# A change to a kernel

A Trainium2 kernel in raw Bass. Each change is traced through the code before it is run; then its result is given, and at the end why.

## The inputs

From the reference program:

~~~python
D_MODEL = 1024
BATCH = 1
SEQ = 256
DEPTH = 2
N_MEM = 256
N_MIXERS = 2
D_MIX = D_MODEL
ML_HEADS = 4
ML_HEAD_DIM = 192
ML_WIDTH = ML_HEADS * ML_HEAD_DIM
ML_CHUNK = 64
RG_WIDTH = 768
RG_BLOCKS = 8
RG_BLOCK_DIM = RG_WIDTH // RG_BLOCKS
RG_CONV = 4
RG_C = 8.0
XA_HEADS = 4
XA_HEAD_DIM = 64
XA_WIDTH = XA_HEADS * XA_HEAD_DIM
PEER_HEADS = 8
PEER_KEYS = 128
PEER_EXPERTS = PEER_KEYS * PEER_KEYS
PEER_HALF = 128
PEER_QDIM = 2 * PEER_HALF
PEER_TOPK = 16
PEER_TOK_BLOCK = 128
DN_ALPHA = (2 * DEPTH) ** 0.25
DN_BETA = (8 * DEPTH) ** -0.25
LN_EPS = 1e-5
N_A = (DEPTH + 1) // 2
N_B = DEPTH // 2
ML_IN = 4 * ML_WIDTH + 2 * ML_HEADS + XA_WIDTH
RG_IN = 2 * RG_WIDTH + XA_WIDTH
N_MIXERS_2 = 4
D_FF = 2816
EPS = 1e-6
S5_GROUP = 16
S5_GROUPS = D_MODEL // S5_GROUP
S5_STATE = 64
DT_MIN = 1e-3
DT_MAX = 1e-1
CONV_W = 31
GM_CHUNK = 128
GM_E = 2 * D_MODEL
GM_HEADS = 8
HEAD_DIM = 64
AT_HEADS = D_MODEL // HEAD_DIM
PATTERNS = ((128, 1), (512, 4), (2048, 16))
BLOCK = 128
def setup_inputs(seed=0):
    out = dict(first_inputs(seed))
    for name, value in second_inputs(seed + 1).items():
        if name != "x":
            out[name + "_2"] = value
    return out
def setup_inputs(seed=0):
    import zlib
    import numpy as np
    out = dict(_drawn_inputs(seed))
    spreads = {}
    factors = {'mlstm_norm_g': 8.0,
     'rglru_conv_b': 5.814,
     'rglru_b_a': 43.955,
     'rglru_b_x': 24.697,
     'peer_w_q': 5.595,
     'peer_subkeys': 5.583,
     'peer_u': 6.181,
     'peer_v': 5.592,
     's5_a_re_2': 200.0,
     's5_b_glu_2': 8.0,
     'cv_b_in_2': 8.0,
     'cv_dw_b_2': 5.117,
     'cv_ln_b_2': 8.0,
     'cv_b_out_2': 6.207,
     's5_a_im_2': 26.712,
     's5_log_dt_2': 28.576,
     's5_b_re_2': 37.168,
     's5_b_im_2': 36.848,
     's5_c_re_2': 37.264,
     's5_c_im_2': 37.32}
    for name, (base, spread) in spreads.items():
        noise = np.random.default_rng([zlib.crc32(name.encode()), seed]).standard_normal(out[name].shape)
        drawn = base * np.exp(spread * noise) if base else spread * noise
        out[name] = __import__('jax').numpy.asarray(drawn.astype(out[name].dtype))
    for name, factor in factors.items():
        out[name] = (out[name] * factor).astype(out[name].dtype)
    return out
~~~

## The kernel

This version passes the check below. Parts that the changes do not touch are left out, as marked.

~~~python
from contextlib import ExitStack
import numpy as np
import concourse.bass as bass
from concourse import mybir
ACT = mybir.ActivationFunctionType
ALU = mybir.AluOpType
AX = mybir.AxisListType.X
F32 = mybir.dt.float32
F32R = mybir.dt.float32r
U32 = mybir.dt.uint32
P = 128
S = 256
TT = S // P
D = 1024
# ... lines 15 to 29 left out
PR_HEADS, PR_K = 8, 16
# ... lines 31 to 49 left out
        self.who, self.found, self.n = who, found, 0
    def step(self, label=None):
        self.n += 1
        if label is not None:
            self.found[label] = (self.who, self.n)
        return 1
def weight_plan(A):
    plan = []
    def columns(name, w, c0, n, p=P):
        plan.append((name, w.rearrange("(k p) n -> p k n", p=p)[:, :, c0:c0 + n], p, w.shape[0] // p, n))
    def rows(name, w, r0, k, p=P):
        plan.append((name, w[r0:r0 + k * p, :].rearrange("(k p) n -> p k n", p=p), p, k, w.shape[1]))
    def mix_out(i, p_main, k_main):
        w = A["w_out"][i]
        for c in range(k_main // 2):
            rows(f"wout{i}.{c}", w, 2 * c * p_main, 2, p_main)
        rows(f"wout{i}.x", w, k_main * p_main, 2)
# ... lines 67 to 72 left out
    def ffn(l, s):
# ... lines 74 to 76 left out
        for c in range(FF_T // 2):
            rows(f"w2.{l}{s}.{c}", A["ffn_w2_2"][l, s // 2], 256 * c, 2)
# ... lines 79 to 89 left out
    def inputs(t, a, b):
        for c in range(a, b):
            plan.append((f"r.xq{c}.{t}", w[2 * P * c:2 * P * c + 2 * P, RG_W:2 * RG_W + XA_W].rearrange("(k p) n -> p k n", p=P), P, 2, RG_W + XA_W))
    def gates(t, a, b):
        for c in range(a, b):
            plan.append((f"r.g{c}.{t}", w[2 * P * c:2 * P * c + 2 * P, 0:RG_W].rearrange("(k p) n -> p k n", p=P), P, 2, RG_W))
    def outputs(t):
        for c in range(4):
            rows(f"wout1.{t}.{c}", A["w_out"][1], 256 * c, 2)
# ... lines 99 to 102 left out
    plan.append(("r.ai", None, P, 4, 448))
# ... lines 104 to 113 left out
    for l in range(DEPTH):
        ffn(l, 0)
        if l == 0:
# ... lines 117 to 120 left out
            for c in range(4):
                rows(f"s.out{c}", A["s5_w_out_2"][0], 256 * c, 2)
        else:
# ... lines 124 to 126 left out
            for c in range(4):
                rows(f"c.out{c}", A["cv_w_out_2"][0], 256 * c, 2)
        ffn(l, 2)
    return plan
HOMES = ("wq0.4", "wq0.5", "wq1.4")
def slots_of(names, slots, start, fixed=()):
    at, last, fills = start, {}, {}
    place = {}
    for name in names:
# ... lines 136 to 147 left out
        fills[n] = fills.get(n, 0) + (name != "r.ai")
        place[name] = (n, fills[n], last.get(n))
# ... lines 150 to 154 left out
def row_plan(A):
    g = [("mnorm", A["mlstm_norm_g"][0])]
    for i in range(DEPTH):
        g += [(f"ln1g{i}", A["ln1_g"][i]), (f"ln1b{i}", A["ln1_b"][i]), (f"ln2g{i}", A["ln2_g"][i]), (f"ln2b{i}", A["ln2_b"][i])]
    for l in range(DEPTH):
        g += [(f"post{l}0", A["norm_post_2"][l, 0])]
        if l == 1:
            g += [("cvbout", A["cv_b_out_2"][0])]
# ... lines 163 to 168 stand in the diff
def build(nc, A, out, known):
    found = {}
    chunks = weight_plan(A)
    chunk_at = {c[0]: i for i, c in enumerate(chunks)}
    ring_at = slots_of([c[0] for c in chunks], RING, 0)
    hi_at = slots_of([c[0] for c in chunks if c[0][:3] in ("w1.", "w2.", "w3.") or c[0][:5] == "s.out"],
                     HI_SLOTS, 2, [("s.out0", 2)])
    rows_at = {r[0]: i for i, r in enumerate(row_plan(A))}
    ctx = ExitStack()
    with ctx:
        base = {}
        def sb(name, shape, dt=F32):
            base[name] = -(-nc.sbuf_base // 32) * 32
            return ctx.enter_context(nc.sbuf_tensor(name, shape, dt))
        def over(name, which, at, *shape):
            return nc.alloc_sbuf_tensor_at(name, [P, *shape], F32R, offset=base[which] + 4 * at)
        names = (["pe_steps", "act_steps", "dve_steps", "pool_steps", "params", "tokens", "memory", "stored"]
                 + [f"weights{i}" for i in range(RING)] + [f"rows{i}" for i in range(ROWS)]
                 + [f"u_rows{i}" for i in range(U_SLOTS)] + [f"v_rows{i}" for i in range(V_SLOTS)]
                 + ["s5_b", "s5_c", "gate_blocks", "scores_home", "rows_home"])
        sems = {n: ctx.enter_context(nc.semaphore(n)) for n in names}
        pe_steps, act_steps, dve_steps, pool_steps, params, tokens, memory, stored, s5_b, s5_c = (
            sems[n] for n in ("pe_steps", "act_steps", "dve_steps", "pool_steps", "params", "tokens", "memory", "stored", "s5_b", "s5_c"))
        def by(label):
            who, n = known[label] if known is not None else ("pe_steps", 1)
            return sems[who], n
        def count_of(label):
            return by(label)[1]
        def landed(name, label):
            n = found.get(("count", name), 0) + 16
            found[("count", name)] = n
            found[label] = (name, n)
            return 16
# ... lines 202 to 205 left out
        rowb = sb("rowb", [P, ROWS, D])
        k_mem = sb("k_mem", [P, DEPTH, 2, S])
        v_mem = sb("v_mem", [P, DEPTH, TT, XA_W])
        ident = sb("ident", [P, P])
# ... lines 210 to 234 left out
        TE = Steps("pe_steps", found)
        AC = Steps("act_steps", found)
        VE = Steps("dve_steps", found)
        PO = Steps("pool_steps", found)
        act, dve, pool, pe = nc.scalar, nc.vector, nc.gpsimd, nc.tensor
        engine_of = {"pe_steps": pe, "act_steps": act, "dve_steps": dve, "pool_steps": pool}
        tile_bank, last_in, banks, next_bank = {}, [None] * BANKS, list(range(BANKS)), [0]
        def open_tile(name):
            b = banks[next_bank[0]]
            if last_in[b] is not None:
                pe.wait_ge(*by("read " + last_in[b]))
            last_in[b], tile_bank[name], next_bank[0] = name, b, (next_bank[0] + 1) % len(banks)
            return ps[:, b, :]
# ... lines 248 to 250 left out
        def tile_of(e, name):
            engine_of[e.who].wait_ge(pe_steps, count_of("tile " + name))
            return ps[:, tile_bank[name], :]
        def chunk(name, e=None):
            _, _, p, k, n = chunks[chunk_at[name]]
            if name in HOMES:
                if e is not None:
                    engine_of[e.who].wait_ge(*by(f"chunk {name}"))
                return home_of(name)
            slot, fill, _ = ring_at[name]
            if e is not None:
                engine_of[e.who].wait_ge(sems[f"weights{slot}"], 16 * fill)
            return ring[0:p, slot, 0:k * n].rearrange("p (k n) -> p k n", k=k)
        def mm(o, l, r, first, last):
            return pe.matmul(o, l, r, start=first, stop=last)
# ... lines 266 to 272 left out
        def act_split(name):
# ... lines 274 to 277 left out
            act.wait_ge(sems[f"weights{slot}"], 16 * fill)
            act.copy(parts(name)[0], flat(name, ring, slot)).then_inc(act_steps, AC.step("hi " + name))
        def dve_split(name):
# ... lines 281 to 283 left out
            dve.wait_ge(sems[f"weights{slot}"], 16 * fill)
# ... lines 285 to 291 left out
            pe.wait_ge(dve_steps, count_of("lo " + b))
            h, r = hi_at[a][0], ring_at[a][0]
            assert (hi_at[b][0], ring_at[b][0]) == (h + 1, r + 1), (a, b)
            return hi_ring[:, h:h + 2, :], lo_ring[:, r:r + 2, :]
        def mm3(o, left, right, first, last):
            mm(o, left[0], right[0], first, False)
            mm(o, left[0], right[1], False, False)
# ... lines 299 to 304 stand in the diff
            for c in range(n_tiles // 2):
                o = open_tile(f"{name}.{c}")
                for k in range(2):
                    for t in range(TT):
                        i = pe.transpose(o[:, 256 * k + 128 * t:256 * k + 128 * t + 128],
                                         src(t, 2 * c + k), ident[:, :])
# ... lines 311 to 314 left out
        def pe_columns(name, w, rhs, m=P, k_tiles=KD):
            o = open_tile(name)
# ... lines 317 to 321 left out
        def pe_token_rows(name, w, lhs, n=256):
            o = open_tile(name)
# ... lines 324 to 329 left out
        def keep_active(o, n):
            eye = ident[:, :].bitcast(mybir.dt.bfloat16)
# ... lines 332 to 355 left out
        def pe_attention_scores(i, q, heads):
            pe.wait_ge(act_steps, count_of(f"xq{i} ready"))
            pe.wait_ge(act_steps, count_of(f"kv{i} ready"))
            for pair in range(len(heads) // 2):
                two = heads[2 * pair:2 * pair + 2]
                tiles = [open_tile(f"xs{i}.{h}") for h in two]
# ... lines 362 to 367 left out
        def pe_attention_turned(i, p_of):
            for h in range(XA_HEADS):
                pe.wait_ge(dve_steps, count_of(f"xp{i}.{h}"))
                o = open_tile(f"xpT{i}.{h}")
                for m in range(2):
                    for t in range(TT):
                        ins = pe.transpose(o[:, 256 * m + 128 * t:256 * m + 128 * t + 128],
                                           p_of(h)[:, t, 128 * m:128 * m + 128], ident[:, :])
                ins.then_inc(pe_steps, TE.step(f"tile xpT{i}.{h}"))
        def pe_attention_out(i, pT_of):
            for pair in range(2):
                for h in (2 * pair, 2 * pair + 1):
                    pe.wait_ge(act_steps, count_of(f"xpT{i}.{h} ready"))
                o = open_tile(f"xo{i}.{pair}")
# ... lines 382 to 418 left out
        def act_attention_turned(i, pT_of):
            for h in range(XA_HEADS):
                o = tile_of(AC, f"xpT{i}.{h}")
                act.copy(pT_of(h).rearrange("p a b -> p (a b)"), o).then_inc(act_steps, AC.step(f"xpT{i}.{h} ready"))
                found[f"read xpT{i}.{h}"] = (AC.who, AC.n)
        def act_attention_out(i, m0):
            for pair in range(2):
                o = tile_of(AC, f"xo{i}.{pair}")
                act.copy(mix_fm[:, m0 + pair, :], o[:, 0:256]).then_inc(act_steps, AC.step(f"read xo{i}.{pair}"))
# ... lines 428 to 431 left out
        def dve_ln_joined(t, rows):
            dve.tensor_tensor(x_tok[:, t, :], x_tok[:, t, :], rows, ALU.add).then_inc(dve_steps, VE.step())
        def dve_ln_sum(t, rows):
            dve.scalar_tensor_tensor(x_tok[:, t, :], x_tok[:, t, :], ALPHA, rows, ALU.mult, ALU.add).then_inc(dve_steps, VE.step())
# ... lines 436 to 438 left out
        def dve_ln_centred(t, g):
            dve.scalar_tensor_tensor(x_tok[:, t, :], x_tok[:, t, :], ln_ag[:, t, 0:1], row(g, VE), ALU.subtract, ALU.mult).then_inc(
                dve_steps, VE.step(f"row {g}"))
        def dve_ln_scaled(t, b, label):
            dve.scalar_tensor_tensor(x_tok[:, t, :], x_tok[:, t, :], ln_std[:, t:t + 1], row(b, VE), ALU.mult, ALU.add).then_inc(
# ... lines 444 to 495 left out
        def x_transposed(name, e, out_of, scale=None, func=None):
            for c in range(KD // 2):
# ... lines 498 to 501 left out
                if scale is None:
                    dst = out_of[:, 2 * c:2 * c + 2, :].rearrange("p a b -> p (a b)")
                    ins = act.copy(dst, o) if e is AC else dve.tensor_copy(dst, o)
                    ins.then_inc(sems[e.who], e.step(f"read {name}.{c}"))
                else:
                    for k in range(2):
# ... lines 508 to 512 left out
                        ins.then_inc(sems[e.who], e.step(f"read {name}.{c}"))
        def wait_transposed(e, name):
            for c in range(KD // 2):
                engine_of[e.who].wait_ge(*by(f"read {name}.{c}"))
# ... lines 517 to 521 left out
        def sp_inputs():
            nc.sync.dma_start(mem_tok, A["mem"][0].rearrange("(t p) d -> p t d", p=P)).then_inc(memory, landed("memory", "mem loaded"))
# ... lines 524 to 526 left out
        def sp_weights():
            for i, (name, src, p, k, n) in enumerate(chunks):
                if i == 2:
                    nc.sync.dma_start(x_tok[:, :, :], A["x"][0].rearrange("(t p) d -> p t d", p=P)).then_inc(tokens, landed("tokens", "x loaded"))
                    nc.sync.wait_ge(memory, count_of("mem loaded"))
# ... lines 532 to 534 left out
                if name == "wq0.5":
                    nc.sync.wait_ge(dve_steps, count_of("row mnorm"))
                if name == "wq1.4":
                    nc.sync.wait_ge(dve_steps, count_of("row ln2b0"))
                if name in HOMES:
                    home = "scores_home" if name == "wq0.4" else "rows_home"
                    for part in range(2):
                        nc.sync.dma_start(home_of(name)[:, part], src[:, 4 * part:4 * part + 4, :]).then_inc(sems[home], landed(home, f"chunk {name}"))
# ... lines 543 to 548 left out
                if name == "r.ai":
                    nc.sync.wait_ge(dve_steps, count_of("gate blocks cleared"))
                    for gate, w in enumerate((A["rglru_w_a"][0], A["rglru_w_x"][0])):
                        blocks = ring[:, slot, 896 * gate:896 * gate + 896].rearrange("p (a c) -> p a c", a=2)
                        for pair, pieces in ((blocks, GATE_PIECES), (gate_corners[:, 2 * gate:2 * gate + 2, :], GATE_CORNERS)):
                            for b, r0, r1, c0, c1, row_at, col_at in pieces:
                                nc.sync.dma_start(pair[row_at:row_at + r1 - r0, :, col_at:col_at + c1 - c0],
                                                  w[b::4, r0:r1, c0:c1].rearrange("g i j -> i g j")).then_inc(
                                    sems["gate_blocks"], landed("gate_blocks", "gate blocks loaded"))
                    continue
                nc.sync.dma_start(ring[0:p, slot, 0:k * n].rearrange("p (k n) -> p k n", k=k), src).then_inc(sems[f"weights{slot}"], landed(f"weights{slot}", f"chunk {name}"))
# ... lines 560 to 589 left out
        def act_param_loads(loads):
            for dst, src in loads:
                act.dma_start(dst, src).then_inc(params, landed("params", "params loaded"))
        gate_b = stat[:, 62:64]
        first_copy = stat[:, 37:38]
        def pool_setup():
            pool.memset(ident[:, :], 0.0).then_inc(pool_steps, PO.step())
# ... lines 597 to 599 left out
            pool.affine_select(out=ident[:, :], in_=ident[:, :], compare_op=ALU.not_equal, fill=1.0, base=0,
                                      pattern=[[-1, P]], channel_multiplier=1).then_inc(pool_steps, PO.step("ident"))
# ... lines 602 to 606 left out
        def dve_setup():
# ... lines 608 to 610 left out
            dve.wait_ge(params, count_of("params loaded"))
            dve.tensor_copy(st_s[64:96, :].rearrange("j (two p) -> j two p", two=2),
                                   st_dt[64:96, :].unsqueeze(2).to_broadcast([32, 2, 64])).then_inc(dve_steps, VE.step("log_dt spread"))
# ... lines 614 to 628 left out
        def pe_setup():
            pe.wait_ge(pool_steps, count_of("ident"))
            keep_active(acc[:, 3, :], 24)
            pe.wait_ge(memory, count_of("mem loaded"))
            pe_transposes("mem", lambda t, k: mem_tok[:, t, 128 * k:128 * k + 128])
        def pe_params():
            pe.wait_ge(dve_steps, count_of("log_dt spread"))
            pe.wait_ge(params, count_of("params loaded"))
# ... lines 637 to 641 left out
            pe.transpose(o[:, 448:496], st_r[0:48, :], ident[0:48, 0:48]).then_inc(pe_steps, TE.step("tile par"))
            o = open_tile("sd")
            pe.transpose(o[0:32, 0:32], st_d[0:32, :], ident[0:32, 0:32]).then_inc(pe_steps, TE.step("tile sd"))
# ... lines 645 to 656 left out
        def act_memory_keys(i):
            o = tile_of(AC, f"kv{i}.k")
            act.copy(k_mem[:, i, :, :].rearrange("p a b -> p (a b)"), o).then_inc(act_steps, AC.step(f"read kv{i}.k"))
        def act_memory_values(i):
            o = tile_of(AC, f"kv{i}.v")
            act.copy(v_mem[:, i, :, :].rearrange("p a b -> p (a b)"), o).then_inc(act_steps, AC.step(f"read kv{i}.v"))
# ... lines 663 to 758 left out
        def wait_transposed_n(e, name, n):
            for c in range(n // 2):
                engine_of[e.who].wait_ge(act_steps, count_of(f"read {name}.{c}"))
        def act_mlstm():
            o = tile_of(AC, "m.xq")
            act.copy(xq0.rearrange("p a b -> p (a b)"), o).then_inc(act_steps, AC.step("read m.xq"))
# ... lines 765 to 770 left out
            for c in (1, 3, 5):
                o = tile_of(AC, f"m.{c}")
                dst = (q_fm if c < 3 else kk_fm)[:, 2 * (c % 3):2 * (c % 3) + 2, :]
                act.copy(dst.rearrange("p a b -> p (a b)"), o).then_inc(act_steps, AC.step(f"read m.{c}"))
# ... lines 775 to 785 left out
            def gated_rows(cs):
                for c in cs:
                    o = tile_of(AC, f"my.{c}")
                    act.copy(mix_fm[:, 2 * c:2 * c + 2, :].rearrange("p a b -> p (a b)"), o).then_inc(act_steps, AC.step(f"read my.{c}"))
# ... lines 790 to 808 left out
        def dve_mlstm():
# ... lines 810 to 815 left out
            dve.tensor_copy(sel[0:4, :, :], ident[0:4, 0:4].unsqueeze(2).to_broadcast([4, ML_HEADS, P])).then_inc(dve_steps, VE.step("sel"))
# ... lines 817 to 894 left out
            g = row("mnorm", VE)[:, 0:ML_W]
            for t in range(TT):
                dve.tensor_tensor(h_tok[:, t, :], h_tok[:, t, :], g, ALU.mult).then_inc(dve_steps, VE.step("row mnorm"))
# ... lines 898 to 923 left out
        NJ = TT * PR_HEADS
        STEPS = DEPTH * NJ
# ... lines 926 to 934 left out
        def place_of(J):
            return J // NJ, J % NJ // PR_HEADS, J % PR_HEADS
# ... lines 937 to 948 left out
        def pe_head_of_tile(i, h, t):
            w = chunk(f"wq{i}.{h}", TE)
            wait_features(f"xp{i}", t)
            o = open_tile(f"pq{i}.{h}.{t}")
# ... lines 953 to 957 left out
            o = open_tile(f"ps{i}.{h}.{t}")
            scores(i, o, h, (t,)).then_inc(pe_steps, TE.step(f"tile ps{i}.{h}.{t}"))
        def pe_query(i, h, t, w):
            o = open_tile(f"pq{i}.{h}.{t}")
# ... lines 962 to 965 left out
        def pe_query_scores(i, h, t):
            pe.wait_ge(act_steps, count_of(f"read pq{i}.{h}.{t}"))
            o = open_tile(f"ps{i}.{h}.{t}")
            scores(i, o, h, (t,)).then_inc(pe_steps, TE.step(f"tile ps{i}.{h}.{t}"))
        def pe_first_heads(J, k):
# ... lines 971 to 974 left out
            def query_scores(h):
                pe.wait_ge(act_steps, count_of(f"read pq0.{h}"))
                o = open_tile(f"ps0.{h}")
# ... lines 978 to 1011 left out
        def pe_second_heads(J, k):
            for name, at, k_query, k_scores in HEADS:
# ... lines 1014 to 1024 left out
                    else:
                        pe_columns(f"pq1.{h}", w, x_fm)
                    if name not in ("2.0", "3.0", "4.0", "5.0"):
                        release(f"wq1.{head_chunk(name)}")
                elif k == k_scores and t:
                    pe_query_scores(1, h, int(t))
                elif k == k_scores:
# ... lines 1032 to 1037 stand in the diff
            pe_memory_values(1)
            pe_tokens("xp0", 1)
            pe_head_of_tile(0, 0, 1)
            release("wq0.0")
            for J in range(STEPS):
                i, t, h = place_of(J)
                if J and h == 0:
                    pe.wait_ge(dve_steps, count_of(f"u used {PR_K * J - 1}"))
                for k in range(PR_K):
# ... lines 1047 to 1052 stand in the diff
                        use_banks(0, 1, 2, 3)
                        last_in[0] = last_in[1] = "value rows"
                        pe_tokens("ffn00", 0)
                    if on_dve(J, k):
                        continue
                    g = PR_K * J + k
                    pe.wait_ge(act_steps, count_of(f"diag {J}.{k}"))
                    pe.wait_ge(sems[f"v_rows{g % V_SLOTS}"], 16 * (g // V_SLOTS + 1))
# ... lines 1061 to 1076 left out
        def act_recurrent(t, j):
# ... lines 1078 to 1082 left out
            elif j == 9:
                act.wait_ge(dve_steps, count_of(f"read r.x.{t}"))
                act.copy(xq_of(t), acc_half(t, 1)[:, 2 * P:4 * P].rearrange("p (a b) -> p a b", a=2)).then_inc(act_steps, AC.step(f"read r.q.{t}"))
# ... lines 1086 to 1096 left out
        def act_peers():
# ... lines 1098 to 1101 left out
            def read_head_of_tile(i, h, t):
                o = tile_of(AC, f"pq{i}.{h}.{t}")
                act.copy(qT[:, h % 2, :, tokens_of(t)], o[:, 0:256].rearrange("p (a n) -> p a n", a=2)).then_inc(act_steps, AC.step(f"read pq{i}.{h}.{t}"))
                o = tile_of(AC, f"ps{i}.{h}.{t}")
                act.copy(sc[:, t, 256 * h:256 * h + 256], o[:, 0:256]).then_inc(act_steps, AC.step(f"read ps{i}.{h}.{t}"))
# ... lines 1107 to 1116 left out
            def read_head(h, i=0):
                o = tile_of(AC, f"pq{i}.{h}")
                act.copy(qT[:, h % 2, :, :].rearrange("p a b -> p (a b)"), o).then_inc(act_steps, AC.step(f"read pq{i}.{h}"))
                o = tile_of(AC, f"ps{i}.{h}")
                act.copy(sc[:, :, 256 * h:256 * h + 256], o.rearrange("p (t n) -> p t n", t=TT)).then_inc(act_steps, AC.step(f"read ps{i}.{h}"))
# ... lines 1122 to 1127 left out
            for J in range(STEPS):
                b = J % 2
                for k in range(PR_K):
# ... lines 1131 to 1133 left out
                    if k == picks.start:
# ... lines 1135 to 1137 left out
                        if J == NJ + PR_HEADS + 2:
# ... lines 1139 to 1143 left out
                    act.activation(diag[:, k, :], ident[:, :], ACT.Copy, scale=coef[b][:, k:k + 1]).then_inc(act_steps, AC.step(f"diag {J}.{k}"))
                if J == 0:
                    read_head(2)
                    numerators(1)
                if J + 3 < PR_HEADS:
                    read_head(J + 3)
                    if J == 1:
# ... lines 1151 to 1156 stand in the diff
                    act_recurrent(ahead, J - PASS[ahead])
                if J > NJ or J < NJ:
                    read_second_heads(J)
                if J + 2 < STEPS:
                    numerators(J + 2)
                if J == STEPS - 4:
                    act.activation(x_tok[:, 1, :], x_tok[:, 1, :], ACT.Copy, scale=ALPHA).then_inc(act_steps, AC.step("x scaled"))
# ... lines 1164 to 1175 left out
        def dve_select(J):
# ... lines 1177 to 1186 left out
            dve.tensor_tensor(cand, sv[b][:, 0, :].unsqueeze(2).to_broadcast([P, PR_K, PR_K]),
                                     sv[b][:, 1, :].unsqueeze(1).to_broadcast([P, PR_K, PR_K]), ALU.add).then_inc(dve_steps, VE.step())
# ... lines 1189 to 1198 left out
            dve.tensor_tensor(eq, ab_f.rearrange("p a b -> p (a b)").unsqueeze(2).to_broadcast([P, 2 * PR_K, PR_K]),
                                     iota16[:, :].unsqueeze(1).to_broadcast([P, 2 * PR_K, PR_K]), ALU.is_equal).then_inc(dve_steps, VE.step())
            dve.wait_ge(dve_steps, VE.n)
            eq4 = eq.rearrange("p (a b) c -> p a b c", a=2)
            dve.tensor_tensor(eq4, eq4, si_f[b].unsqueeze(2).to_broadcast([P, 2, PR_K, PR_K]), ALU.mult).then_inc(dve_steps, VE.step())
# ... lines 1204 to 1212 left out
        def act_x_row(i, t):
# ... lines 1214 to 1221 left out
            for half in range(2):
                act.copy(x_row(i, t)[:, 512 * half:512 * half + 512], x_tok[:, t, 512 * half:512 * half + 512]).then_inc(act_steps, AC.step(f"x row {i}.{t}"))
        def dve_dots(J, k0, k1):
# ... lines 1225 to 1228 left out
            if k0 == 0 and h == 0:
                dve.wait_ge(act_steps, count_of(f"x row {i}.{t}"))
            for k in range(k0, k1):
                g = PR_K * J + k
                dve.wait_ge(sems[f"u_rows{g % U_SLOTS}"], 16 * (g // U_SLOTS + 1))
# ... lines 1234 to 1236 left out
        def dve_coef(J, k=0):
# ... lines 1238 to 1249 left out
        def dve_value_rows():
            J = STEPS - 1
            dve.wait_ge(act_steps, count_of("x scaled"))
            for k in range(DVE_FROM, PR_K):
                g = PR_K * J + k
                dve.wait_ge(sems[f"v_rows{g % V_SLOTS}"], 16 * (g // V_SLOTS + 1))
# ... lines 1256 to 1280 left out
        def dve_peers():
# ... lines 1282 to 1284 left out
            def between(J, at):
# ... lines 1286 to 1291 left out
                second = J - NJ - PR_HEADS
# ... lines 1293 to 1330 left out
        def pool_peers():
            def gather(J, k, ring_, sem_, slots, used, table):
# ... lines 1333 to 1335 left out
                pool.indirect_dma_start(ring_[:, g % slots, :], None, table,
                                                  bass.IndirectOffsetOnAxis(ix[J % 4][:, k:k + 1].bitcast(U32), 0),
                                                  element_offset=0).then_inc(sems[f"{sem_}{g % slots}"], landed(f"{sem_}{g % slots}", f"{sem_} {g}"))
            def values(J, k):
# ... lines 1340 to 1345 left out
                    return [at]
                if J == STEPS - 1:
                    first = PR_K * (J - 1)
                    if k < 4:
                        return [first + k]
                    return [first + 2 * k - 4, first + 2 * k - 3] if k < 12 else [first + k + 8]
# ... lines 1352 to 1364 stand in the diff
                    if J < STEPS:
                        gather(J, k, u_ring, "u_rows", U_SLOTS, "u", u_table)
                    for v in values(J, k):
                        gather(v // PR_K, v % PR_K, v_ring, "v_rows", V_SLOTS, "v", v_table)
        r_pad = area(23100, RG_K, P + RG_CONV - 1)
        r_l1 = area(23100, RG_K, P)
# ... lines 1371 to 1413 left out
        def pe_gate_pair(t, pair):
            if t == 0 and pair == 0:
                pe.wait_ge(sems["gate_blocks"], count_of("gate blocks loaded"))
            xc = xc_of(t)
            blocks = ring[:, ring_at["r.ai"][0], 0:4 * 448].rearrange("p (g c) -> p g c", g=4)
            tile = open_tile(f"r.ri{pair}.{t}")
# ... lines 1420 to 1437 left out
        def pe_tile_scores(t, side):
            pe.wait_ge(act_steps, count_of(f"read r.q.{t}"))
            pe.wait_ge(act_steps, count_of("kv1 ready"))
            o = open_tile(f"xs1.{t}.{side}")
            rows = slice(64 * side, 64 * side + 64)
            for pair in range(2):
                i = mm(o[:, 256 * pair:256 * pair + 256], xq_of(t)[rows, pair, :], k_mem[rows, 1, pair, :], True, True)
            i.then_inc(pe_steps, TE.step(f"tile xs1.{t}.{side}"))
        def pe_tile_turned(t):
            pe.wait_ge(dve_steps, count_of(f"shares {t}"))
            for pair in range(2):
                o = open_tile(f"xpT1.{t}.{pair}")
                for h in range(2):
                    for m in range(2):
                        i = pe.transpose(o[:, 256 * h + P * m:256 * h + P * m + P], share_of(2 * pair + h)[:, P * m:P * m + P], ident[:, :])
                i.then_inc(pe_steps, TE.step(f"tile xpT1.{t}.{pair}"))
        def pe_tile_attention(t):
            o = open_tile(f"xo1.{t}")
# ... lines 1456 to 1514 left out
        def act_tile_turned(t):
            for pair in range(2):
                o = tile_of(AC, f"xpT1.{t}.{pair}")
                act.copy(turned_of(t, pair), o).then_inc(act_steps, AC.step(f"read xpT1.{t}.{pair}"))
        def act_tile_attention(t):
            o = tile_of(AC, f"xo1.{t}")
            act.copy(mix_fm[:, RG_K:KD, tokens_of(t)], o[:, 0:2 * P].rearrange("p (a b) -> p a b", a=2)).then_inc(act_steps, AC.step(f"read xo1.{t}"))
# ... lines 1522 to 1620 left out
        def act_post(n, src, t, gain, ready, junk):
# ... lines 1622 to 1625 left out
            for half in range(2):
                if half:
                    act.wait_ge(dve_steps, count_of(f"gain {n}.{t}.1"))
                act.activation(junk[:, 512 * half:512 * half + 512], src(t, half), ACT.Square, accum_out=psq_of[:, t, half:half + 1]).then_inc(act_steps, AC.step(f"psq {n}.{t}.{half}"))
# ... lines 1630 to 1632 left out
        def dve_post(n, src, t, tmp, ready, last):
            g = row("post" + n[3:], VE)
            dve.wait_ge(*by(ready(t)))
            for half in (1, 0):
                if half == 0:
                    dve.wait_ge(act_steps, count_of(f"psq {n}.{t}.0"))
                dve.tensor_tensor(tmp[:, t, 512 * half:512 * half + 512], src(t, half), g[:, 512 * half:512 * half + 512], ALU.mult).then_inc(
# ... lines 1640 to 1662 left out
        def pe_tokens(n, t, warm=0):
# ... lines 1664 to 1667 left out
            if n[:3] == "mid":
                pe.wait_ge(dve_steps, count_of(f"hn {n}.{t}"))
                src = lambda k: hn[:, t, 128 * k:128 * k + 128]
            else:
                pe.wait_ge(dve_steps, count_of(f"x {n}.{t}"))
                src = lambda k: x_tile(t, k)
# ... lines 1674 to 1702 left out
        def act_plain(n, t):
            for half in range(2):
                o = tile_of(AC, f"{n}t.{t}.{half}")
                act.copy(x_fm[:, 4 * half:4 * half + 4, tokens_of(t)], o.rearrange("p (k n) -> p k n", k=4)).then_inc(
# ... lines 1707 to 1734 left out
        def dve_boundary(n, nxt, src, tmp, ready, first=None):
# ... lines 1736 to 1815 left out
        def act_ffn(l, s, nxt, after=()):
            n = f"ffn{l}{s}"
            names = ffn_chunks(l, s)
            def hidden(i):
                c, t = UNITS[i]
                o = tile_of(AC, f"{n}h.{i}")
                act.copy(a_hi[:, 2 * c:2 * c + 2, tokens_of(t)], o[:, 0:256].rearrange("p (f n) -> p f n", f=2)).then_inc(
# ... lines 1823 to 1841 left out
        def dve_ffn(l, s, nxt, after=()):
# ... lines 1843 to 1944 left out
        def pool_s5_loads():
            for n, name in enumerate(("s5_c_re_2", "s5_c_im_2")):
                for two in range(2):
                    pool.dma_start(c_raw[:, n, :, 64 * two:64 * two + 64],
                                            A[name][0].rearrange("(m g) h p -> (g h) m p", g=8)).then_inc(s5_c, landed("s5_c", "s5 c loaded"))
            for n, name in enumerate(("s5_b_re_2", "s5_b_im_2")):
                for two in range(2):
                    pool.dma_start(b_raw[64 * two:64 * two + 64, n, :, :],
                                            A[name][0].rearrange("(j two) p h -> two p j h", two=2)[two]).then_inc(s5_b, landed("s5_b", "s5 b loaded"))
        def pe_s5():
# ... lines 1955 to 1958 left out
            for c in range(1, 4):
# ... lines 1960 to 1962 left out
                if c < 3:
                    part = c - 1
                    pe.wait_ge(s5_c, count_of("s5 c loaded"))
# ... lines 1966 to 2035 left out
        def u4_rows(e, c):
            o = tile_of(e, f"s.u{c}")
            for m in range(S5_L):
                for q in range(4):
                    dst = u4[32 * m:32 * m + 32, 8 * c + q:8 * c + 8:4, :]
                    src = o[32 * q:32 * q + 32, :].rearrange("p (a c m) -> p m a c", a=2, m=S5_L)[:, m, :, :]
                    ins = act.copy(dst, src) if e is AC else dve.tensor_copy(dst, src)
                    ins.then_inc(sems[e.who], e.step(f"read s.u{c}"))
        def y_rows(l, q, half):
            dst = y_fm[32 * q:32 * q + 32, 4 * half:4 * half + 4, l::S5_L]
            src = y_lo[half][32 * l:32 * l + 32, q::4, :]
# ... lines 2047 to 2050 left out
        def act_s5_lags(g):
# ... lines 2052 to 2055 left out
            for m in range(S5_L):
                act.copy(tm[32 * m:32 * m + 32, g % 2, :, 32 * m:P], o[:, :, 0:P - 32 * m]).then_inc(act_steps, AC.step(f"read s.k{g}"))
        def act_s5_bbz(g):
            if g >= 2:
                act.wait_ge(pe_steps, count_of(f"tile s.k{g - 2}"))
            for part in range(2):
                for two in range(2):
                    r = slice(64 * two, 64 * two + 64)
                    dst = bbz[r, g % 2, part, :, :].rearrange("p q (m two h) -> p two q m h", m=S5_L, two=2)[:, two, :, :, :]
                    act.copy(dst, bbk[r, :, part, 4 * g:4 * g + 4, :].rearrange("p m j h -> p j m h")).then_inc(act_steps, AC.step(f"bbz {g}"))
        def act_s5_wb(g):
            if g >= 2:
                act.wait_ge(pe_steps, count_of(f"tile s.v{g - 2}"))
            for part in range(2):
                o = tile_of(AC, f"s.b{part}.{g}")
                act.copy(wb[:, g % 2, part, :, :].rearrange("p a b -> p (a b)"), o).then_inc(act_steps, AC.step(f"read s.b{part}.{g}"))
# ... lines 2072 to 2089 left out
        def act_s5():
# ... lines 2091 to 2125 left out
            def rows_y(half):
                act.wait_ge(act_steps, AC.n)
                act.wait_ge(pe_steps, count_of("s.y 5"))
                for q in range(S5_L - Y_ACT[half], S5_L):
                    for l in range(S5_L):
                        dst, src = y_rows(l, q, half)
                        act.copy(dst, src).then_inc(act_steps, AC.step(f"y act {half}"))
# ... lines 2133 to 2172 left out
        def pool_s5_ang(g):
            if g >= 2:
                pool.wait_ge(act_steps, count_of(f"cs {g - 2}"))
            pool.tensor_tensor(ang[g % 2], s5v(V_ANG4)[:, 4 * g:4 * g + 4].unsqueeze(2).to_broadcast([P, 4, S5_C]),
                               t_row[:, 0:S5_C].unsqueeze(1).to_broadcast([P, 4, S5_C]), ALU.mult).then_inc(pool_steps, PO.step(f"ang {g}"))
# ... lines 2178 to 2222 left out
        def c_power(eng, E, k, t1, t2):
            states = near_states if E is VE else of_states
            eng.tensor_tensor(t1, cpu[:, 0, :, :, :], states(V_AR[k]), ALU.mult).then_inc(sems[E.who], E.step())
            eng.tensor_tensor(t2, cpu[:, 0, :, :, :], states(V_AI[k]), ALU.mult).then_inc(sems[E.who], E.step())
            eng.wait_ge(sems[E.who], E.n)
            eng.tensor_tensor(cpu[:, k, 0, :, :], t1[:, 0, :, :], t2[:, 1, :, :], ALU.add).then_inc(sems[E.who], E.step())
            eng.tensor_tensor(cpu[:, k, 1, :, :], t1[:, 1, :, :], t2[:, 0, :, :], ALU.subtract).then_inc(sems[E.who], E.step())
            eng.wait_ge(sems[E.who], E.n)
        def dve_times(re_out, im_out, src, ar, ai):
            dve.tensor_tensor(d_tmp1, src, near_states(ar), ALU.mult).then_inc(dve_steps, VE.step())
            dve.tensor_tensor(d_tmp2, src, near_states(ai), ALU.mult).then_inc(dve_steps, VE.step())
# ... lines 2234 to 2237 left out
        def dve_s5_params():
# ... lines 2239 to 2270 left out
            dve.tensor_tensor(d_eye[0:32, :, :], ident[0:32, 0:32].unsqueeze(1).to_broadcast([32, 32, 32]),
                              col_s5[0:32, 96:128].unsqueeze(2).to_broadcast([32, 32, 32]), ALU.mult).then_inc(dve_steps, VE.step("d eye"))
# ... lines 2273 to 2310 left out
        def dve_s5():
            n = "mid01"
            dve_s5_params()
            dve.wait_ge(s5_b, count_of("s5 b loaded"))
# ... lines 2315 to 2347 left out
            for q in range(S5_L - Y_ACT[0]):
                for l in range(S5_L):
                    dst, src = y_rows(l, q, 0)
                    dve.tensor_copy(dst, src).then_inc(dve_steps, VE.step("y dve 0"))
            dve.wait_ge(act_steps, count_of("y gelu 3"))
            for q in range(S5_L - Y_ACT[1]):
                for l in range(S5_L):
                    dst, src = y_rows(l, q, 1)
                    dve.tensor_copy(dst, src).then_inc(dve_steps, VE.step("y dve 1"))
# ... lines 2357 to 2462 left out
        def act_conv():
            n = "mid11"
            act.wait_ge(pe_steps, count_of("acc ffn10.1"))
            for k in range(15):
                act.activation(c_diag[:, k, :], ident[:, :], ACT.Copy, scale=tap_of(PE_TAP, k)).then_inc(act_steps, AC.step(f"tap {k}"))
# ... lines 2468 to 2476 left out
            for k in range(15, CV_TAPS):
                act_products(len(POOL_TAPS), SHARED, min(k - 15, POOL_SHARE), min(k - 14, POOL_SHARE))
                act.wait_ge(pe_steps, count_of(f"tap used {k - 15}"))
                act.activation(c_diag[:, k % 15, :], ident[:, :], ACT.Copy, scale=tap_of(PE_TAP, k)).then_inc(act_steps, AC.step(f"tap {k}"))
# ... lines 2481 to 2489 left out
            act.sqrt(stat[:, 38:39], ident[:, 0:1]).then_inc(act_steps, AC.step())
# ... lines 2491 to 2493 left out
            act.activation(stat[:, 37:38], ident[:, 0:1], ACT.Silu).then_inc(act_steps, AC.step())
# ... lines 2495 to 2502 left out
        def dve_conv():
# ... lines 2504 to 2524 left out
            for f in DVE_TAPS:
                dve.wait_ge(dve_steps, count_of(f"read c.{f}"))
                at = 0
                for k, ahead in GATED_AT[f].items():
# ... lines 2529 to 2551 left out
            for t in range(TT):
                for half in range(2):
                    v = c_tile(t)[:, 4 * half:4 * half + 4, :]
                    dve.tensor_tensor(v, v, o[:, tokens_of(t)].unsqueeze(1).to_broadcast([P, 4, P]), ALU.subtract).then_inc(
# ... lines 2556 to 2561 left out
            for t in range(TT):
# ... lines 2563 to 2565 left out
                for half in range(2):
                    v = c_tile(t)[:, 4 * half:4 * half + 4, :]
                    dve.tensor_tensor(v, v, c_rstd[:, tokens_of(t)].unsqueeze(1).to_broadcast([P, 4, P]), ALU.mult).then_inc(
                        dve_steps, VE.step(f"normed c{t}.{half}"))
            for name in ffn_chunks(1, 2)[:2]:
                dve_split(name)
            def out_rows(t):
                dve.wait_ge(pe_steps, count_of(f"acc {n}.{t}"))
                dve.tensor_tensor(tmp_c[:, t, :], acc_rows(t), row("cvbout", VE), ALU.add).then_inc(dve_steps, VE.step(f"c out {t}"))
                dve.wait_ge(dve_steps, VE.n)
                found["row cvbout"] = (VE.who, VE.n)
# ... lines 2577 to 2582 stand in the diff
                name, src = plan[i]
                if i >= ROWS:
                    pool.wait_ge(dve_steps, count_of("row " + plan[i - ROWS][0]))
                w = src.shape[0]
                pool.dma_start(rowb[:, i % ROWS, 0:w], src.partition_broadcast(P)).then_inc(sems[f"rows{i % ROWS}"], landed(f"rows{i % ROWS}", f"row loaded {name}"))
        @block.tensor
        def _(_):
# ... lines 2590 to 2593 left out
            pe.wait_ge(tokens, count_of("x loaded"))
# ... lines 2595 to 2605 left out
        def _(_):
            loads = param_loads()
            act_param_loads(loads[:2])
            act.wait_ge(pool_steps, count_of("ident"))
            act.copy(first_copy, ident[:, 0:1]).then_inc(act_steps, AC.step())
# ... lines 2611 to 2649 left out
        def _(_):
            pool_setup()
            pool.wait_ge(pe_steps, count_of("tile kv0.k"))
            pool_rows(0, 3)
# ... lines 2654 to 2656 left out
            pool_rows(9, 12)
            pool_s5()
            pool_rows(12, 16)
            pool_conv()
        @block.sync
        def _(sync):
            sp_inputs()
            sp_weights()
            for t in range(TT):
                sync.wait_ge(dve_steps, count_of(f"x end.{t}"))
                sync.dma_start(out[0, P * t:P * t + P, :], x_tok[:, t, :]).then_inc(stored, landed("stored", "stored"))
# ... lines 2668 to 2675 left out
def kernel(**inputs):
    import concourse.bacc as bacc
    from concourse.bass_utils import run_bass_kernel_spmd
    def program(known):
        nc = bacc.Bacc("TRN2", target_bir_lowering=False, num_devices=1)
        A = {n: nc.dram_tensor(f"in_{n}", inputs[n].shape, F32, kind="ExternalInput").ap() for n in _INS}
# ... lines 2682 to 2688 left out
~~~

## The check

Each version is built for the chip and then run in the instruction-level simulator with its race detector on. The run must end, and the outputs must be finite and agree with the reference within bounds. A version can fail by a data race, a semaphore race, a deadlock, NaN or inf, wrong values, a read of memory that it has not written, or a refusal by the build. The simulator fills memory that was never written with NaN and refuses most reads of bytes that still belong to an earlier tile.

## Change 1, to the kernel above

~~~diff
--- before.py
+++ after.py
@@ -163,6 +163,7 @@
         g += [(f"post{l}1", A["norm_post_2"][l, 1]), (f"post{l}2", A["norm_post_2"][l, 2])]
     return g
 ROWS = 4
+SPREAD_AT = {5: 5, 3: 6, 4: 7, 6: 8, 7: 23, 8: 24}
 COL_PRE, COL_D, COL_GLU, COL_BIN, COL_DWB, COL_LNG, COL_LNB = 0, 48, 56, 64, 80, 88, 96
 COL_ROWS = 104
 RG_CB, RG_BA, RG_BX, RG_LAM = (RG_K * (RG_CONV + n) for n in range(4))
@@ -299,6 +300,9 @@
             return mm(o, left[1], right[0], False, last)
         def row(name, e):
             i = rows_at[name]
+            if i in SPREAD_AT:
+                engine_of[e.who].wait_ge(act_steps, count_of(f"read {name}.1"))
+                return rowb[:, i % ROWS, :]
             engine_of[e.who].wait_ge(sems[f"rows{i % ROWS}"], 16 * (i // ROWS + 1))
             return rowb[:, i % ROWS, :]
         def pe_transposes(name, src, n_tiles=KD):
@@ -1032,6 +1036,20 @@
                     pe.wait_ge(act_steps, count_of(f"read pq1.{h}"))
                     o = open_tile(f"ps1.{h}")
                     scores(1, o, h, range(TT)).then_inc(pe_steps, TE.step(f"tile ps1.{h}"))
+        def pe_row_spread(J, k):
+            for name, i in rows_at.items():
+                if SPREAD_AT.get(i) == J and k in (12, 13):
+                    if k == 12:
+                        pe.wait_ge(sems[f"rows{i % ROWS}"], 16 * (i // ROWS + 1))
+                    o = open_tile(f"{name}.{k - 12}")
+                    mm(o, ident[0:1, 0:1].to_broadcast([1, P]), rowb[0:1, i % ROWS, 512 * (k - 12):512 * (k - 12) + 512], True, True).then_inc(
+                        pe_steps, TE.step(f"tile {name}.{k - 12}"))
+        def act_row_spread(J):
+            for name, i in rows_at.items():
+                if SPREAD_AT.get(i) == J:
+                    for half in range(2):
+                        o = tile_of(AC, f"{name}.{half}")
+                        act.copy(rowb[:, i % ROWS, 512 * half:512 * half + 512], o).then_inc(act_steps, AC.step(f"read {name}.{half}"))
         def pe_peers():
             pe_head_of_tile(0, 1, 0)
             pe_memory_keys(1)
@@ -1047,6 +1065,7 @@
                     if J < PR_HEADS:
                         pe_first_heads(J, k)
                     pe_second_heads(J, k)
+                    pe_row_spread(J, k)
                     for ahead in range(TT):
                         pe_recurrent(ahead, J - PASS[ahead], k)
                     if J == STEPS - 1 and k == 0:
@@ -1151,6 +1170,7 @@
                         read_head_of_tile(0, 1, 1)
                     if J + 4 == PR_HEADS:
                         act_x_row(0, 1)
+                act_row_spread(J)
                 if J == NJ:
                     read_second_heads(J)
                 for ahead in range(TT):
@@ -1352,13 +1372,13 @@
                 return [at] if k >= 8 else []
             for J in range(STEPS + 1):
                 if J == 2:
-                    pool_rows(5, 7)
+                    pool_row_starts(5, 7)
                 if J == 5:
                     pool.wait_ge(pe_steps, count_of("used wq0.5"))
-                    pool_rows(3, 5)
-                if J == NJ + 7:
+                    pool_row_starts(3, 5)
+                if J == NJ + 6:
                     pool.wait_ge(pe_steps, count_of("used wq1.4"))
-                    pool_rows(7, 9)
+                    pool_row_starts(7, 9)
                 if J < STEPS:
                     pool.wait_ge(dve_steps, count_of(f"ix {J}"))
                 for k in range(PR_K):
@@ -2577,6 +2597,14 @@
             dve_boundary(n, "ffn12", out_half, area(0, TT, D), lambda t: f"c out {t}", out_rows)
         def out_half(t, half):
             return tmp_c[:, t, 512 * half:512 * half + 512]
+        def pool_row_starts(a, b):
+            plan = row_plan(A)
+            for i in range(a, b):
+                name, src = plan[i]
+                if i >= ROWS:
+                    pool.wait_ge(dve_steps, count_of("row " + plan[i - ROWS][0]))
+                pool.dma_start(rowb[0:1, i % ROWS, :], src.rearrange("(a n) -> a n", a=1)).then_inc(
+                    sems[f"rows{i % ROWS}"], landed(f"rows{i % ROWS}", f"row loaded {name}"))
         def pool_rows(a, b):
             plan = row_plan(A)
             for i in range(a, b):
~~~

### Trace

1. The hunks, in order.
 - `SPREAD_AT` maps row index to step: 5→5, 3→6, 4→7, 6→8, 7→23, 8→24.
 - `row` makes readers of those rows wait on `act_steps` for `read {name}.1` instead of on `rows{slot}`.
 - `pe_row_spread` opens two PSUM tiles at k = 12 and 13, with K=1 matmuls from `rowb[0:1]`. `act_row_spread` copies them into all 128 partitions of `rowb`.
 - `pe_peers` calls the first after `pe_second_heads`. The Act loop calls the second before both `read_second_heads` sites and before `act_recurrent`.
 - Pool calls `pool_row_starts` for (5,7), (3,5) and (7,9), the last at `NJ + 6` instead of `NJ + 7`.
 - `pool_row_starts` loads partition 0 only.

2. Indices. `row_plan` starts with mnorm = 0. Then come ln1g0 = 1, ln1b0 = 2, ln2g0 = 3, ln2b0 = 4, ln1g1 = 5, ln1b1 = 6, ln2g1 = 7, ln2b1 = 8. The three Pool ranges cover exactly 3 to 8, the keys of `SPREAD_AT`. `STEPS` is 2·16 = 32, so every key's step is reached. No row is loaded narrow and then read wide without a spread.

3. Semaphore counts. Row 5 is slot 1, and the PE wait is `16 * (5 // 4 + 1)` = 32, where row 1 gave 16. Row 3 is slot 3 and waits for 16. Row 4 is slot 0 and waits for 32. Row 6 is slot 2 and waits for 32. Row 7 is slot 3 and waits for 32. Row 8 is slot 0 and waits for 48. Each narrow DMA still adds 16 to the same semaphore, so row 9 on slot 1 still waits for 48. Each wait needs every increment so far, and Pool issues a slot's next row DMA only after its wait for the DVE label of the slot's old row, so no partial count of a later DMA can satisfy it. The counts agree.

4. Is the spread legal and correct? The stationary operand is `ident[0:1, 0:1].to_broadcast([1, P])`, one partition holding 1.0 read 128 times. The moving operand is 512 floats on partition 0. Both are F32 and start in partition 0. The output is 128 × 512 fp32, which is 2048 bytes, one bank, the limit the Trainium skill's PSUM page gives per matmul. With `start` True, it overwrites rather than accumulates. A product with 1.0 gives the row on each output partition. `ident` is ready from `pe_setup`. ScalarE may read PSUM and write SBUF, so the operands fit.

5. Can Act overwrite partition 0 while PE reads it? Half 0 writes columns 0 to 511 after `tile {name}.0`, whose increment sits on the matmul that read those columns. Half 1 does the same for 512 to 1023. The increment is attached to the engine instruction, so it marks completion. That hazard is closed.

6. Can Act overwrite an older row on partitions 1 to 127, which the narrow DMA no longer covers? Row 5 follows row 1: Pool waits for `row ln1g0`, PE waits for the DMA, and Act waits for PE. The chain orders the old DVE read before the Act write. Slots 3 and 0 also serve as the weight home. Pool waits for `used wq0.5` or `used wq1.4` before its DMA, so the same chain covers the home. SP's refill with wq1.4 waits for `row ln2b0`, a DVE read after the spread. Rows 9 to 12 wait for the DVE labels of rows 5 to 8.

7. Does a DVE reader see the whole row? `read {name}.1` is the second Act copy. Act increments are counted in queue order, and ScalarE is a strict FIFO by the Trainium skill's TensorE page. Reaching that number covers half 0 too.

8. Can DVE wait for a spread that itself needs DVE? Layer 0's tile 0 ends at J = 7. Rows 3 and 4 are spread at J = 6 and 7, both within the value sums for that tile. Rows 5 and 6 serve the layer 1 mixer, which comes later. Rows 7 and 8 are spread at 23 and 24, while tile 0 of layer 1 ends at 23. If DVE asked for ln2b1 before producing the coefficients of J = 24, a cycle would form. Act's special case is at `NJ + PR_HEADS + 2` = 26, which suggests the LN for that tile comes after 24. The lines of `between` are left out, so this stays unproved.

9. Does the earlier Pool wait stall? At pool J = 22 the wait `used wq1.4` precedes the u gathers of step 22 and whatever `values(22, k)` fetches. The release must come from PE before it needs those gathers. The `HEADS` table giving its step is left out. Printed lines show only that 4.0 does not release. Nothing printed puts the release too late.

10. Do PE and Act agree on tile order? Act reads the spread tiles before `read_second_heads(J)`. PE opens them at k = 12 and 13. If a second head has its query and scores both before k = 12 at J = 23 or 24, PE would wait for `read pq1.{h}` while Act waits for `tile {name}.0`, a cycle. At J = 5 to 8 there is no first-head conflict, as `read_head(J + 3)` stops at J = 4. For J = 23 and 24 the deciding values in `HEADS` are left out.

11. Banks. `open_tile` waits for the read of the bank's last tile, and both new tiles have a matching `read` label at .0 and .1. With names distinct from all printed ones, no label collides. Act's diag work for step J does not visibly need PE to pass k = 13 of the same step.

12. Weighing. Values, counts and hazards close on printed lines. The riskiest new access is Act's full-width write into a `rowb` slot, closed by the Pool wait on the old row followed by the PE and Act waits. What remains is a possible hang around J = 22 to 24, through the earlier `used wq1.4` wait or Act's spread-before-heads order. No printed line establishes either cycle, so the forecast is a pass with real doubt.

Verdict before the run: it passes the check (chance of passing: 62 in 100).

### Result

The version passed the check. It also gave the right result on a Trainium2 chip.

## Why change 1 passed

A near version deadlocked:

~~~text
DeadlockException: Deadlock detected!
simulate(): machine quiescent with 10 timeline(s) still parked — deadlock:
  Core 0: DVE waits for PL, PL waits for DVE.
  Core 0: DVE is stuck at I-13026 (CustomDveAnt, kernel.py:1255): u_rows0 (Sem118) is 160 and must be >= 176. PL I-18321 (DMACopy, kernel.py:1356) would add 16, but comes 4 instructions after I-18314, where PL is stuck; 53 more instructions would add to it.
  Core 0: PL is stuck at I-18314 (DMACopy, kernel.py:2605): dve_steps (Sem102) is 386 and must be >= 2552. DVE I-22979 (ISA, kernel.py:1255) would add 1, but comes 1 instruction after I-13026, where DVE is stuck; 2168 more instructions would add to it.
[cut]
~~~

From that version to this one:

~~~diff
--- before.py
+++ after.py
@@ -2602,5 +2602,6 @@
             for i in range(a, b):
                 name, src = plan[i]
-                pool.wait_ge(dve_steps, count_of("row " + plan[i - ROWS][0]))
+                if i >= ROWS:
+                    pool.wait_ge(dve_steps, count_of("row " + plan[i - ROWS][0]))
                 pool.dma_start(rowb[0:1, i % ROWS, :], src.rearrange("(a n) -> a n", a=1)).then_inc(
                     sems[f"rows{i % ROWS}"], landed(f"rows{i % ROWS}", f"row loaded {name}"))
~~~

The easiest place to break is the first fill of slot 3. `pool_row_starts(3, 5)` starts with i = 3, while `ROWS` is 4, so row 3 has no predecessor in its slot. The line `if i >= ROWS:` skips the wait there. Row 4 still waits for `plan[0]`, mnorm.

Without that line `plan[i - ROWS]` is `plan[-1]`, which Python reads as the last row of the plan. Pool then waits for a DVE label near the end of the kernel. The message fits: Pool is stuck at I-18314 with `dve_steps` at 386 where 2552 is needed, and the source is the `pool_row_starts` DMA. The message gives no row, but it must be row 3: the two versions differ only for i below `ROWS`, and 3 is the only such i in the ranges (5, 7), (3, 5) and (7, 9).

The u-row gathers follow that call on Pool's queue. DVE is stuck with `u_rows0` at 160 where 176 is needed, and Pool's I-18321, which would add the 16, comes 4 instructions after the stuck one. Each engine waits for the other.

The deciding rule comes from the code (the index -1 picks the last entry) and the message shows the cycle. With the guard, the run finishes with right values in the simulator and on the chip.

The trace in hindsight. The forecast was right. Steps 3 to 7 carried it, but no step tested i = 3 against the guard.

Step 12 is false in "closed by the Pool wait on the old row": that holds for rows 4 to 8, while row 3 gives 3 - 4 = -1 and has no old row and no such wait.

Step 9 is incomplete in "only that 4.0 does not release": the printed tuple excludes four names, 2.0, 3.0, 4.0 and 5.0, and every other name in that branch does release its chunk.

Steps 8, 9 and 10 rested on left-out lines, as they said, and step 11 on what is "not visibly" needed. The result settles their doubts: no cycle arises from the `used wq1.4` wait at J = 22, from the layer norm rows, or from the order of spread and second heads.

To carry over. When a loop that waits for the previous user of a slot runs over the first fills too, evaluate the predecessor's index at the smallest i: a negative one silently names an entry counted from the end (-1 the last), and the wait can close a cycle unless a guard skips it.
